# A change to a kernel

A Trainium2 kernel in Tile for eight cores. Each change is traced through the code before it is run; then its result is given, and at the end why.

## The inputs

From the reference program:

~~~python
D_MODEL = 1024
BATCH = 1
SEQ = 256
DEPTH = 2
N_MIXERS = 3
D_FF = 2816
RMS_EPS = 1e-6
S5_WIDTH = D_MODEL
S5_GROUP = 16
S5_GROUPS = S5_WIDTH // S5_GROUP
S5_STATE = 64
S5_CHUNK = 128
S5_DT_MIN = 1e-3
S5_DT_MAX = 1e-1
SB_HEAD_DIM = 64
SB_HEADS = D_MODEL // SB_HEAD_DIM
SB_BLOCK = 128
LRU_WIDTH = D_MODEL
LRU_BLOCK_WIDTH = 256
LRU_BLOCKS = LRU_WIDTH // LRU_BLOCK_WIDTH
LRU_CONV = 4
LRU_C = 8.0
N_S5 = len(range(0, DEPTH, N_MIXERS))
N_SB = len(range(1, DEPTH, N_MIXERS))
N_LRU = len(range(2, DEPTH, N_MIXERS))
kernel_name = "hybrid_s5_stickbreak_rglru_macaron"
~~~

The reference program's inputs, by name, type and shape, before any split over the cores:

~~~text
x: bfloat16 [1, 256, 1024]
ffn1_norm: bfloat16 [2, 1024]
ffn1_w_in: bfloat16 [2, 1024, 5632]
ffn1_w_out: bfloat16 [2, 2816, 1024]
mix_norm: bfloat16 [2, 1024]
ffn2_norm: bfloat16 [2, 1024]
ffn2_w_in: bfloat16 [2, 1024, 5632]
ffn2_w_out: bfloat16 [2, 2816, 1024]
final_norm: bfloat16 [1024]
s5_w_in: bfloat16 [1, 1024, 1024]
s5_lam_re: bfloat16 [1, 64, 64]
s5_lam_im: bfloat16 [1, 64, 64]
s5_log_dt: bfloat16 [1, 64]
s5_b_re: bfloat16 [1, 64, 64, 16]
s5_b_im: bfloat16 [1, 64, 64, 16]
s5_c_re: bfloat16 [1, 64, 16, 64]
s5_c_im: bfloat16 [1, 64, 16, 64]
s5_d: bfloat16 [1, 1024]
s5_w_out: bfloat16 [1, 1024, 2048]
sb_w_qkv: bfloat16 [1, 1024, 3072]
sb_w_out: bfloat16 [1, 1024, 1024]
lru_w_in: bfloat16 [0, 1024, 2048]
lru_conv_w: bfloat16 [0, 4, 1024]
lru_conv_b: bfloat16 [0, 1024]
lru_w_a: bfloat16 [0, 4, 256, 256]
lru_b_a: bfloat16 [0, 4, 256]
lru_w_x: bfloat16 [0, 4, 256, 256]
lru_b_x: bfloat16 [0, 4, 256]
lru_lambda: bfloat16 [0, 1024]
lru_w_out: bfloat16 [0, 1024, 1024]
~~~

## The kernel

This version passes the check below. Parts that the changes do not touch are left out, as marked.

~~~python
import math
from concourse import mybir
import concourse.bass as bass
AF = mybir.ActivationFunctionType
ALU = mybir.AluOpType
AX = mybir.AxisListType
BF = mybir.dt.bfloat16
F32 = mybir.dt.float32
ALL = ("core_a", "core_b", "hbm")
D = 1024
EPS = 1e-6
HT = 128
NEG = -1.0e30
MAGIC = 12582912.0
E_ = mybir.EngineType
ENG = {E_.PE, E_.SP, E_.DVE, E_.Activation, E_.Pool}
def input_shard_spec():
    return {
        "x": (None, None, ALL),
        "ffn1_norm": (None, ALL),
        "ffn2_norm": (None, ALL),
        "mix_norm": (None, ALL),
# ... lines 23 to 36 left out
def kernel(tc, ins, outs):
    nc = tc.nc
    out = outs[0]
    DEP = mybir.DependencyInfo(mybir.DependencyClass.Sync, mybir.DependencyReason.DATA)
    def after(later, earlier):
        if earlier is not None:
            tc.add_manual_dep(later.ins, earlier.ins.name, DEP, reason="pace loads")
    with tc.sbuf_pool(name="cst", bufs=1) as cp, tc.sbuf_pool(name="wrk", bufs=2) as wp, tc.psum_pool(
        name="ps", bufs=1
    ) as pp, tc.manual_schedule(engines=ENG):
        def sb(shape, dt, name):
            return cp.tile(shape, dt, name=name)
        def tmp(shape, dt, name, bufs=2):
            return wp.tile(shape, dt, name=name, tag=name, bufs=bufs)
        def big(shape, name):
            n = math.prod(shape[1:])
            t = wp.tile([128, 264], F32, name=name, tag="big", bufs=11)[:, :n]
            if len(shape) == 3:
                return t.rearrange("p (a b) -> p a b", a=shape[1])
            if len(shape) == 4:
                return t.rearrange("p (a b c) -> p a b c", a=shape[1], b=shape[2])
            return t
        def ps_mm(shape=(128, 2, 128), dt=F32):
            return pp.tile(list(shape), dt, name="mm", tag="mm", bufs=3)
        def ps_pt(shape=(128, 4, 128), dt=F32):
            return pp.tile(list(shape), dt, name="pt", tag="pt", bufs=2)
        def ps_sm(shape=(128, 128), dt=F32):
            return pp.tile(list(shape), dt, name="sm", tag="sm", bufs=2)
        def ps_st(shape=(128, 128), dt=F32):
            return pp.tile(list(shape), dt, name="st", tag="st", bufs=1)
# ... lines 67 to 82 left out
        G_F1, G_MX, G_F2, G_FIN = 0, 2, 4, 6
# ... lines 84 to 91 left out
        identf = sb([128, 128], F32, "identf")
# ... lines 93 to 95 left out
        identb = sb([128, 128], BF, "identb")
# ... lines 97 to 105 left out
        def table(func):
            nc.scalar.activation(out=dum[:], in_=nhalf[:], func=func)
        def warm(ps, n, w=512):
            for _ in range(n):
                nc.tensor.matmul(ps[:, 0:w], lhsT=dz[:, 0:128], rhs=dz[:, 0:w], start=True, stop=True)
# ... lines 111 to 130 left out
        def ld_wout(i, part):
            _, w, l = wsrc[i]
            if part == 0:
                return nc.sync.dma_start(
                    out=wout[i][:, 0:2, :], in_=w[l, 0:256, :].rearrange("(k p) f -> p k f", p=128)
                )
            return nc.sync.dma_start(out=wout[i][0:96, 2, :], in_=w[l, 256:352, :])
        def ld_cols(dst, src):
            return nc.sync.dma_start(out=dst, in_=src.rearrange("(k p) f -> p k f", p=128))
        def loads_ffn(i):
            return [(lambda g=g, h=h: ld_win(i, g, h)) for g in range(2) for h in range(2)] + [
                (lambda p=p: ld_wout(i, p)) for p in range(2)
            ]
        lre = sb([128, 4], BF, "lre")
        lim = sb([128, 4], BF, "lim")
        ldt = sb([128, 4], BF, "ldt")
        bre = sb([128, 4, 16], BF, "bre")
        bim = sb([128, 4, 16], BF, "bim")
        cre = sb([128, 2, 64], BF, "cre")
        cim = sb([128, 2, 64], BF, "cim")
        dsk = sb([128, 1], BF, "dsk")
        BL = sb([128, 2, 4, 4, 2, 16], BF, "p_BL")
        WX = sb([128, 2, 4, 4, 128], BF, "p_WX")
        def small_a():
            with nc.allow_non_contiguous_dma(reason="small"):
                for g in range(2):
                    nc.scalar.dma_start(
                        out=ldt[64 * g : 64 * g + 64, :],
                        in_=ins["s5_log_dt"][0].rearrange("(k g) -> g k", g=2)[g][None, :].broadcast_to([64, 4]),
# ... lines 160 to 162 left out
        def small_b():
            with nc.allow_non_contiguous_dma(reason="small"):
                for t, n in ((cre, "s5_c_re"), (cim, "s5_c_im")):
                    nc.gpsimd.dma_start(
                        out=t[:], in_=ins[n][0].rearrange("g h s -> (g h) s").unsqueeze(1).broadcast_to([128, 2, 64])
                    )
# ... lines 169 to 172 left out
        def small_d():
            with nc.allow_non_contiguous_dma(reason="small"):
                nc.sync.dma_start(out=gb[:, 2:4], in_=ins["mix_norm"].rearrange("l p -> p l"))
                nc.sync.dma_start(out=gb[:, 4:6], in_=ins["ffn2_norm"].rearrange("l p -> p l"))
                nc.sync.dma_start(out=gb[:, 6:7], in_=ins["final_norm"].rearrange("(p o) -> p o", o=1))
                nc.sync.dma_start(out=dsk[:], in_=ins["s5_d"][0].rearrange("(p o) -> p o", o=1))
        it = sb([128, 22], F32, "p_it")
        dec = sb([128, 8, 33], F32, "p_dec")
        mk = sb([128, 8], F32, "p_mk")
        def pool_consts():
            for lo, n, st_ in ((0, 5, 1), (5, 8, 4), (13, 9, 32)):
                nc.gpsimd.iota(
                    it[:, lo : lo + n],
                    pattern=[[st_, n]],
                    base=0,
                    channel_multiplier=0,
                    allow_small_or_imprecise_dtypes=True,
                )
            nc.gpsimd.memset(WX[:, 1].rearrange("p b c d -> p (b c d)"), 0.0)
        def pool_consts2():
            nc.gpsimd.affine_select(
                out=mk[:], in_=ones[:, 0:8], compare_op=ALU.is_ge, fill=0.0, base=0, pattern=[[-16, 8]], channel_multiplier=1
            )
            nc.gpsimd.affine_select(
                out=mk[:], in_=mk[:], compare_op=ALU.is_ge, fill=0.0, base=15, pattern=[[16, 8]], channel_multiplier=-1
            )
            nc.gpsimd.memset(dec[:], 0.0)
        def gains():
            nc.vector.tensor_copy(gf[:, 0:2], gb1[:])
# ... lines 202 to 204 left out
        for v in range(2):
            queue.append(lambda v=v: ld_cols(s5wout[:, v], ins["s5_w_out"][0, :, bass.ds(pid * 128 + D * v, 128)]))
        queue += loads_ffn(1) + loads_ffn(2)
        for v in range(3):
            queue.append(lambda v=v: ld_cols(wqkv[:, v], ins["sb_w_qkv"][0, :, bass.ds(pid * 128 + D * v, 128)]))
        queue.append(lambda: ld_cols(sbwo[:], ins["sb_w_out"][0]))
        queue += loads_ffn(3)
        def pace(gate, n):
            for _ in range(n):
                if queue:
                    after(queue.pop(0)(), gate)
# ... lines 216 to 218 left out
        ) as cc:
            sems = list(cc.sems)
            def allgather(dst, src):
                sem = sems.pop(0)
                inc = cc.remote_dma_broadcast_einops(dst, src, remote_sem=sem, repeat="R p f -> S p R f")
                cc.wait_inc(sem, inc, acquire=[dst])
            def alltoall(dst, src):
                sem = sems.pop(0)
                inc = cc.remote_dma_broadcast_einops(dst, src, remote_sem=sem, rearrange="R p S f -> S p R f")
                cc.wait_inc(sem, inc, acquire=[dst])
# ... lines 229 to 232 left out
            sqs = [None, None]
            def fin_a(s, dve=False):
                sq = tmp([128, HT], BF, "sq")
                if dve:
                    nc.vector.tensor_tensor(out=sq[:], in0=hP[s][:], in1=hP[s][:], op=ALU.mult)
                else:
                    nc.scalar.activation(out=sq[:], in_=hP[s][:], func=AF.Square)
                sqs[s] = sq
            def fin_b(s, name):
                st = ps_st()
                nc.tensor.matmul(st[:, 0:1], lhsT=sqs[s][:], rhs=onesb[:], start=True, stop=True)
                ms = sb([128, 1], F32, f"ms_{name}_{s}")
                i = nc.vector.tensor_copy(ms[:], st[:, 0:1])
                allgather(rs[name, s][:], ms[:])
                return i
            def fin_c(s, gnext):
                if gnext is not None:
                    t = tmp([128, HT], F32, "hgP", 4)
                    nc.scalar.activation(out=t[:], in_=hP[s][:], func=AF.Copy, scale=gf[:, gnext : gnext + 1])
                    hgP[s] = t
            def stats(s, name):
                a = tmp([128, 1], F32, "st_a", 4)
                nc.vector.tensor_reduce(out=a[:], in_=rs[name, s][:, :, 0], op=ALU.add, axis=AX.X)
                b = tmp([128, 1], F32, "st_b", 4)
                nc.vector.tensor_scalar(b[:], a[:], 1.0 / D, EPS, ALU.mult, ALU.add)
                r = tmp([128, 1], F32, "rstd", 4)
                nc.gpsimd.tensor_tensor(out=r[:], in0=b[:], in1=nhalf[:], op=ALU.pow)
                rstd[s] = r
            def bcast_r(s):
                st = ps_st()
                nc.tensor.matmul(
                    st[:], lhsT=rstd[s][:].broadcast_to([128, 128]), rhs=identf[:], start=True, stop=True
                )
                t = tmp([128, HT], F32, "rb", 4)
                nc.vector.tensor_copy(t[:], st[:])
                rb[s] = t
            class FFN:
                def __init__(self, i, src, name, gcur, gnext, tiles=None):
                    self.i, self.src, self.name, self.gcur, self.gnext = i, src, name, gcur, gnext
                    self.tiles = tiles or {}
                    self.act = [None, None]
                    self.part = {}
                def mm(self, s, c, gs=(0, 1)):
                    m = 128 if c < 2 else 96
                    if (s, c) not in self.tiles:
                        self.tiles[s, c] = ps_mm()
                    ps = self.tiles[s, c]
                    hall = rx[self.src, s]
                    for g in gs:
                        for k in range(8):
                            nc.tensor.matmul(
                                ps[:m, g, :],
                                lhsT=win[self.i][:, g, k, 128 * c : 128 * c + m],
                                rhs=hall[:, k, :],
                                start=k == 0,
                                stop=k == 7,
                                skip_group_check=True,
                            )
                def ev_a(self, s, c):
                    if self.act[s] is None:
                        self.act[s] = tmp([128, 3, HT], BF, "act", 3)
                    m = 128 if c < 2 else 96
                    tv = tmp([128, 2, HT], BF, "tv", 4)
                    nc.vector.tensor_tensor(
                        out=tv[:m],
                        in0=self.tiles[s, c][:m],
                        in1=rb[s][:m].unsqueeze(1).broadcast_to([m, 2, HT]),
                        op=ALU.mult,
                    )
                    sl = tmp([128, HT], BF, "sl", 4)
                    nc.scalar.activation(out=sl[:m], in_=tv[:m, 0, :], func=AF.Silu)
                    self.part[s, c] = (sl, tv)
                def ev_b(self, s, c):
                    m = 128 if c < 2 else 96
                    sl, tv = self.part[s, c]
                    nc.vector.tensor_tensor(out=self.act[s][:m, c, :], in0=sl[:m], in1=tv[:m, 1, :], op=ALU.mult)
                def out(self, s, mid=None, gap=None):
                    snd = tmp([128, 8, HT], BF, "psend", 2)
                    pts = [ps_pt(), ps_pt()]
                    def om(j, ks):
                        for k in ks:
                            kk = 128 if k < 2 else 96
                            nc.tensor.matmul(
                                pts[j // 4][:, j % 4, :],
                                lhsT=wout[self.i][:kk, k, 128 * j : 128 * j + 128],
                                rhs=self.act[s][:kk, k, :],
                                start=k == 0,
                                stop=k == 2,
                                skip_group_check=True,
                            )
                    om(0, (0, 1))
                    om(4, (0, 1))
                    om(0, (2,))
                    for j in range(1, 4):
                        om(j, range(3))
                    om(4, (2,))
                    last = None
                    for jj in range(2):
                        if jj == 1:
                            for j in range(5, 8):
                                om(j, range(3))
                        elif mid:
                            mid()
                        pt = pts[jj]
                        nc.scalar.copy(snd[:, 4 * jj : 4 * jj + 2, :], pt[:, 0:2, :])
                        last = nc.vector.tensor_copy(snd[:, 4 * jj + 2 : 4 * jj + 4, :], pt[:, 2:4, :])
                        if jj == 0 and gap:
                            gap()
                    alltoall(rx[self.name + "_p", s][:], snd[:])
                    return last
                def sum_a(self, s):
                    r = rx[self.name + "_p", s]
                    ps = ps_sm()
                    for k in range(8):
                        nc.tensor.matmul(ps[:], lhsT=identb[:], rhs=r[:, k, :], start=k == 0, stop=k == 7)
                    gcur = self.gcur
                    send = tmp([128, HT], BF, "send", 4)
                    nc.vector.scalar_tensor_tensor(
                        out=send[:], in0=ps[:], scalar=gh[:, gcur : gcur + 1], in1=hgP[s][:], op0=ALU.mult, op1=ALU.add
                    )
                    allgather(rx[self.name + "_h", s][:], send[:])
                    self.sps = ps
                def sum_b(self, s):
                    h = tmp([128, HT], F32, "hP", 4)
                    nc.vector.scalar_tensor_tensor(
                        out=h[:], in0=self.sps[:], scalar=0.5, in1=hP[s][:], op0=ALU.mult, op1=ALU.add
                    )
                    hP[s] = h
                    fin_a(s)
                    fin_c(s, self.gnext)
                def first(self, prev, prev_fin):
                    stats(0, self.src)
                    self.mm(0, 0)
                    self.mm(0, 1)
                    prev()
                    bcast_r(0)
                    self.ev_a(0, 0)
                    self.ev_a(0, 1)
                    self.ev_b(0, 0)
                    self.ev_b(0, 1)
                    self.mm(0, 2)
                    self.ev_a(0, 2)
                    prev_fin()
                    self.ev_b(0, 2)
                def rest(self, n):
                    pace(self.out(0, gap=lambda: stats(1, self.src)), n[0])
                    self.mm(1, 0)
                    bcast_r(1)
                    self.ev_a(1, 0)
                    self.mm(1, 1)
                    self.ev_a(1, 1)
                    self.ev_b(1, 0)
                    self.sum_a(0)
                    self.ev_b(1, 1)
                    self.sum_b(0)
                    self.mm(1, 2)
                    self.ev_a(1, 2)
                    self.ev_b(1, 2)
                    pace(self.out(1, mid=lambda: pace(fin_b(0, self.name + "_h"), n[1])), n[2])
                def tail(self):
                    self.sum_a(1)
                    self.sum_b(1)
                def tail_fin(self, n):
                    pace(fin_b(1, self.name + "_h"), n)
            S = {}
            def s5_setup_pre():
                V = nc.vector
                t1 = sb([128, 4], F32, "p_t1")
                t2 = sb([128, 4], F32, "p_t2")
                inv = sb([128, 4], F32, "p_inv")
                V.tensor_tensor(out=t1[:], in0=lre[:], in1=lre[:], op=ALU.mult)
                V.tensor_tensor(out=t2[:], in0=lim[:], in1=lim[:], op=ALU.mult)
                V.tensor_tensor(out=t1[:], in0=t1[:], in1=t2[:], op=ALU.add)
                V.reciprocal(inv[:], t1[:])
                ivr = sb([128, 4], F32, "p_ivr")
                ivi = sb([128, 4], F32, "p_ivi")
# ... lines 409 to 411 left out
            def s5_setup_0():
                V = nc.vector
# ... lines 414 to 447 left out
            def s5_setup_1():
                V = nc.vector
# ... lines 450 to 477 left out
            def s5_setup_2(part):
                V = nc.vector
                if part == 0:
                    sh4 = [128, 4, 4, 16]
                    ber = S["ber"][:].unsqueeze(3).broadcast_to(sh4)
                    bei = S["bei"][:].unsqueeze(3).broadcast_to(sh4)
                    br_ = bre[:].unsqueeze(1).broadcast_to(sh4)
                    bi_ = bim[:].unsqueeze(1).broadcast_to(sh4)
                    w = S["bw"] = [big(sh4, f"bb{i}") for i in range(4)]
                    V.tensor_tensor(out=w[0], in0=ber, in1=br_, op=ALU.mult)
                    V.tensor_tensor(out=w[1], in0=bei, in1=bi_, op=ALU.mult)
                    V.tensor_tensor(out=w[2], in0=ber, in1=bi_, op=ALU.mult)
                    V.tensor_tensor(out=w[3], in0=bei, in1=br_, op=ALU.mult)
                    return
                w = S["bw"]
                for g in range(2):
                    q = slice(64 * g, 64 * g + 64)
                    if part == 1:
                        V.tensor_tensor(out=BL[q, 0, :, :, g, :], in0=w[0][q], in1=w[1][q], op=ALU.subtract)
                    else:
                        V.tensor_tensor(out=BL[q, 1, :, :, g, :], in0=w[2][q], in1=w[3][q], op=ALU.add)
            def s5_setup_n():
                nc.scalar.activation(out=S["sinp"][:, 1], in_=S["sinp"][:, 0], func=AF.Copy, scale=-1.0)
            def s5_setup_t():
                V = nc.gpsimd
# ... lines 503 to 515 left out
                def v(x):
                    return x.rearrange("p k (a b) -> p k a b", b=8)
                V.tensor_tensor(out=t[0][:], in0=A(0), in1=B(1), op=ALU.mult)
                V.tensor_tensor(out=t[1][:], in0=A(1), in1=B(0), op=ALU.mult)
                V.tensor_tensor(out=v(sinp[:, 0]), in0=t[0][:], in1=t[1][:], op=ALU.add)
                V.tensor_tensor(out=t[0][:], in0=A(1), in1=B(1), op=ALU.mult)
                V.tensor_tensor(out=t[1][:], in0=A(0), in1=B(0), op=ALU.mult)
                V.tensor_tensor(out=v(cos[:]), in0=t[0][:], in1=t[1][:], op=ALU.subtract)
                S["cos"], S["sinp"], S["dec"] = cos, sinp, dec
            S["WX"] = WX
            def s5_setup_m():
                par = sb([128, 2], F32, "p_par")
                km = sb([128, 4], F32, "p_km")
                nc.vector.tensor_reduce(out=par[:], in_=mk[:].rearrange("p (k q) -> p q k", q=2), op=ALU.add, axis=AX.X)
                nc.vector.tensor_reduce(out=km[:], in_=mk[:].rearrange("p (k q) -> p k q", q=2), op=ALU.add, axis=AX.X)
                S.update(par=par, km=km)
            wxp = []
            def s5_setup_b(j):
                if True:
                    pt = ps_mm([128, 4, 128], BF)
                    for t in range(4):
                        nc.tensor.transpose(pt[:, t, :], BL[:, j, 3 - t].rearrange("p k g h -> p (k g h)"), identb[:])
                    wxp.append(pt)
            def s5_setup_w(j):
                for k in range(4):
                    q = slice(32 * k, 32 * k + 32)
                    if j == 0:
                        nc.scalar.copy(WX[q, j, :, k, :], wxp[j][q])
                    else:
                        nc.vector.tensor_copy(WX[q, j, :, k, :], wxp[j][q])
            cms = []
            def s5_setup_cm():
                for j, c in enumerate((cre, cim)):
                    cm = sb([128, 2, 64], BF, f"p_cm{j}")
                    nc.vector.tensor_tensor(
                        out=cm[:], in0=c[:], in1=S["par"][:].unsqueeze(2).broadcast_to([128, 2, 64]), op=ALU.mult
                    )
                    cms.append(cm)
            def s5_setup_c():
                CT = []
                for j in range(2):
                    pt = ps_sm([128, 128], BF)
                    nc.tensor.transpose(pt[:], cms[j][:].rearrange("p a b -> p (a b)"), identb[:])
                    t = sb([128, 4, 32], BF, f"p_CT{j}")
                    nc.scalar.copy(t[:].rearrange("p a b -> p (a b)"), pt[:])
                    CT.append(t)
                nct = sb([128, 4, 32], BF, "p_nct")
                nc.scalar.activation(out=nct[:], in_=CT[1][:], func=AF.Copy, scale=-1.0)
                S["CT"], S["nct"] = CT, nct
            def s5_setup_k():
                V = nc.vector
                CT = S["CT"]
                nct, km = S["nct"], S["km"]
                KD = sb([128, 4, 128], BF, "p_KD")
                dd = big([128, 128], "p_dd")
                dskf = sb([128, 1], F32, "p_dskf")
                nc.gpsimd.tensor_copy(dskf[:], dsk[:])
                nc.gpsimd.tensor_scalar(dd, identf[:], dskf[:], None, ALU.mult)
                pk = ps_pt()
                for d in range(4):
                    for j, c in enumerate((CT[0], nct)):
                        nc.tensor.matmul(
                            pk[:, d, :],
                            lhsT=BL[:, j, d].rearrange("p k g h -> p (k g h)"),
                            rhs=c[:].rearrange("p a b -> p (a b)"),
                            start=j == 0,
                            stop=j == 1,
                        )
                kt = big([128, 128], "p_kt")
                V.tensor_tensor(
                    out=kt.rearrange("p (k m) -> p k m", m=32),
                    in0=pk[:, 0, :].rearrange("p (k m) -> p k m", m=32),
                    in1=km[:].unsqueeze(2).broadcast_to([128, 4, 32]),
                    op=ALU.mult,
                )
                V.tensor_tensor(out=KD[:, 0, :], in0=kt, in1=dd, op=ALU.add)
                V.tensor_tensor(
                    out=KD[:, 1:4, :].rearrange("p d (k m) -> p d k m", m=32),
                    in0=pk[:, 1:4, :].rearrange("p d (k m) -> p d k m", m=32),
                    in1=km[:].unsqueeze(1).unsqueeze(3).broadcast_to([128, 3, 4, 32]),
                    op=ALU.mult,
                )
                S["KD"] = KD
            def s5_setup_d(h):
                V = nc.vector
                CT = S["CT"]
                if h == 0:
                    S["VV"] = sb([128, 2, 4, 4, 32], BF, "p_VV")
                VV = S["VV"]
                sv = [128, 2, 4, 32]
                if True:
                    q = slice(2 * h, 2 * h + 2)
                    lrv = S["lr"][:, 2 * h + 1 : 2 * h + 3, :].unsqueeze(3).broadcast_to(sv)
                    liv = S["li"][:, 2 * h + 1 : 2 * h + 3, :].unsqueeze(3).broadcast_to(sv)
                    ct = [CT[j][:].unsqueeze(1).broadcast_to(sv) for j in range(2)]
                    v = [big(sv, f"vv{i}") for i in range(4)]
                    nct = S["nct"][:].unsqueeze(1).broadcast_to(sv)
                    P_ = nc.gpsimd
                    P_.tensor_tensor(out=v[0], in0=lrv, in1=ct[0], op=ALU.mult)
                    P_.tensor_tensor(out=v[1], in0=liv, in1=ct[1], op=ALU.mult)
                    P_.tensor_tensor(out=VV[:, 0, q], in0=v[0], in1=v[1], op=ALU.subtract)
                    P_.tensor_tensor(out=v[2], in0=lrv, in1=nct, op=ALU.mult)
                    P_.tensor_tensor(out=v[3], in0=liv, in1=ct[0], op=ALU.mult)
                    P_.tensor_tensor(out=VV[:, 1, q], in0=v[2], in1=v[3], op=ALU.subtract)
            us = [None, None]
            sst = [None, None]
            ws = [None, None]
            def s5_u(s, src):
                hall = rx[src, s]
                ps = ps_sm()
                for k in range(8):
                    nc.tensor.matmul(ps[:], lhsT=s5win[:, k, :], rhs=hall[:, k, :], start=k == 0, stop=k == 7)
                bcast_r(s)
                u = tmp([128, 4, 32], BF, "u")
                nc.vector.tensor_tensor(
                    out=u[:].rearrange("p t c -> p c t"),
                    in0=ps[:].rearrange("p (c t) -> p c t", t=4),
                    in1=rb[s][:].rearrange("p (c t) -> p c t", t=4),
                    op=ALU.mult,
                )
                us[s] = u
            xis = [None, None]
            def s5_xa(s):
                u = us[s]
                px = ps_mm()
                for j in range(2):
                    for k in range(4):
                        for t in range(4):
                            nc.tensor.matmul(
                                px[:, j, 32 * k : 32 * k + 32],
                                lhsT=WX[:, j, t, k, :],
                                rhs=u[:, t, :],
                                start=t == 0,
                                stop=t == 3,
                            )
                c0 = 32 * s
                sh = [128, 2, 4, 32]
                cosn = S["cos"][:, :, c0 + 1 : c0 + 33]
                sinn = S["sinp"][:, :, :, c0 + 1 : c0 + 33]
                a = big(sh, "ra")
                b = big(sh, "rbb")
                xi = big([128, 2, 4, 33], "xs")
                pxv = px[:].rearrange("p j (k c) -> p j k c", k=4)
                nc.vector.tensor_tensor(out=a, in0=pxv, in1=cosn.unsqueeze(1).broadcast_to(sh), op=ALU.mult)
                nc.vector.tensor_tensor(out=b, in0=pxv[:, ::-1], in1=sinn, op=ALU.mult)
                nc.vector.tensor_tensor(out=xi[:, :, :, 1:33], in0=a, in1=b, op=ALU.add)
                xis[s] = xi
            def s5_xs(s):
                xi = xis[s]
                if s == 0:
                    nc.vector.memset(xi[:, :, :, 0], 0.0)
                else:
                    nc.vector.tensor_copy(xi[:, :, :, 0], ws[0][:, :, :, 32])
                w = big([128, 2, 4, 33], "wst")
                nc.vector.tensor_tensor_scan(
                    w[:].rearrange("p a b c -> p (a b c)"),
                    S["dec"][:].rearrange("p a b -> p (a b)"),
                    xi[:].rearrange("p a b c -> p (a b c)"),
                    0.0,
                    ALU.mult,
                    ALU.add,
                )
                ws[s] = w
            def s5_xu(s):
                w = ws[s]
                c0 = 32 * s
                sh = [128, 2, 4, 32]
                cosc = S["cos"][:, :, c0 : c0 + 32]
                sinc = S["sinp"][:, :, :, c0 : c0 + 32]
                st = tmp(sh, BF, "sst")
                a2 = big(sh, "ra2")
                b2 = big(sh, "rb2")
                nc.vector.tensor_tensor(out=a2, in0=w[:, :, :, 0:32], in1=cosc.unsqueeze(1).broadcast_to(sh), op=ALU.mult)
                nc.vector.tensor_tensor(out=b2, in0=w[:, ::-1, :, 0:32], in1=sinc, op=ALU.mult)
                nc.vector.tensor_tensor(out=st[:], in0=a2, in1=b2, op=ALU.subtract)
                sst[s] = st
            def s5_y(s, name):
                u, st = us[s], sst[s]
                py = ps_mm([128, 4, 32])
                for d in range(4):
                    nc.tensor.matmul(
                        py[:, d:4, :], lhsT=S["KD"][:, d, :], rhs=u[:, 0 : 4 - d, :], start=d == 0, stop=False, skip_group_check=True
                    )
                for t in range(4):
                    for j in range(2):
                        for k in range(4):
                            nc.tensor.matmul(
                                py[32 * k : 32 * k + 32, t, :],
                                lhsT=S["VV"][:, j, t, k, :],
                                rhs=st[:, j, k, :],
                                start=False,
                                stop=(t == 3 and j == 1),
                                tile_position=(0, 32 * k),
                                skip_group_check=True,
                            )
                z = tmp([128, HT], BF, "z")
                i = nc.scalar.activation(
                    out=z[:].rearrange("p (c t) -> p c t", t=4),
                    in_=py[:].rearrange("p t c -> p c t"),
                    func=AF.Gelu_apprx_tanh,
                )
                allgather(rx[name + "_p", s][:], z[:])
                return i
            def s5_out(s, name, gcur, gnext):
                zall = rx[name + "_p", s]
                ps = ps_mm()
                for v in (1, 0):
                    for k in range(8):
                        nc.tensor.matmul(
                            ps[:, v, :], lhsT=s5wout[:, v, k, :], rhs=zall[:, k, :], start=k == 0, stop=k == 7
                        )
                tg = tmp([128, HT], F32, "tg")
                nc.scalar.activation(out=tg[:], in_=ps[:, 1, :], func=AF.Tanh, scale=0.5)
                t1 = tmp([128, HT], F32, "t1")
                nc.vector.scalar_tensor_tensor(
                    out=t1[:], in0=tg[:], scalar=1.0, in1=ps[:, 0, :], op0=ALU.add, op1=ALU.mult
                )
                send = tmp([128, HT], BF, "send", 4)
                i = nc.vector.scalar_tensor_tensor(
                    out=send[:], in0=t1[:], scalar=gh[:, gcur : gcur + 1], in1=hgP[s][:], op0=ALU.mult, op1=ALU.add
                )
                allgather(rx[name + "_h", s][:], send[:])
                h = tmp([128, HT], F32, "hP", 4)
                nc.vector.scalar_tensor_tensor(
                    out=h[:], in0=t1[:], scalar=0.5, in1=hP[s][:], op0=ALU.mult, op1=ALU.add
                )
                hP[s] = h
                fin_a(s)
                fin_c(s, gnext)
                return i
            kT = sb([128, 256], BF, "kT")
            vt = sb([128, 2, 128], BF, "vt")
            qT = [None, None]
            wts = [None, None]
            zer = sb([128, 256], F32, "zer")
            nc.gpsimd.memset(zer[:], 0.0)
            mneg = sb([128, 128], BF, "mneg")
            def att_setup():
                m = sb([128, 128], F32, "mnegf")
                nc.gpsimd.memset(m[:], NEG)
                nc.gpsimd.affine_select(
                    out=m[:], in_=m[:], compare_op=ALU.is_ge, fill=0.0, base=0, pattern=[[1, 128]], channel_multiplier=-1
                )
                nc.gpsimd.tensor_copy(mneg[:], m[:])
            def att_qkv(s, src):
                hall = rx[src, s]
                ps = ps_mm()
                for v in range(2):
                    for k in range(8):
# ... lines 765 to 777 left out
            def att_l(s):
                nk = 128 * (s + 1)
                pls = []
                for hd in range(2):
                    q = slice(64 * hd, 64 * hd + 64)
                    pl = ps_mm([128, 256])
                    nc.tensor.matmul(pl[:, 0:nk], lhsT=qT[s][q, :], rhs=kT[q, 0:nk], start=True, stop=False, skip_group_check=True)
                    nc.tensor.matmul(
                        pl[:, nk - 128 : nk], lhsT=identb[:], rhs=mneg[:], start=False, stop=True, skip_group_check=True
                    )
                    pls.append(pl)
                for hd in range(2):
                    kp = big([128, 257], "kp")
                    nc.gpsimd.memset(kp[:, nk : nk + 1], 1.0)
                    nc.scalar.activation(out=kp[:, 0:nk], in_=pls[hd][:, 0:nk], func=AF.Sigmoid, scale=-0.125)
                    aw[s, hd] = [kp]
                for hd in range(2):
                    sg = tmp([128, 256], BF, "sg")
                    nc.scalar.activation(out=sg[:, 0:nk], in_=pls[hd][:, 0:nk], func=AF.Sigmoid, scale=0.125)
                    aw[s, hd].append(sg)
                wts[s] = []
            def att_s(s, hd):
                nk = 128 * (s + 1)
                kp, sg = aw[s, hd]
                P = tmp([128, 256], BF, "P")
                nc.vector.tensor_tensor_scan(
                    P[:, 0:nk][:, ::-1], kp[:, 1 : nk + 1][:, ::-1], zer[:, 0:nk], 1.0, ALU.mult, ALU.add
                )
                w = tmp([128, 256], BF, "w", 4)
                nc.vector.tensor_tensor(out=w[:, 0:nk], in0=sg[:, 0:nk], in1=P[:, 0:nk], op=ALU.mult)
                wts[s].append(w)
            def att_o(s, name):
                nb = s + 1
                pt = ps_pt([128, 4, 128], BF)
                for hd in range(2):
                    for b in range(nb):
                        nc.tensor.transpose(pt[:, hd * nb + b, :], wts[s][hd][:, 128 * b : 128 * b + 128], identb[:])
                wT = tmp([128, 4, 128], BF, "wT")
                for hd in range(2):
                    o_, i_ = wT[:, hd * nb : hd * nb + nb, :], pt[:, hd * nb : hd * nb + nb, :]
                    if hd == 0:
                        nc.vector.tensor_copy(o_, i_)
                    else:
                        nc.scalar.copy(o_, i_)
                po = ps_sm()
                for hd in range(2):
                    q = slice(64 * hd, 64 * hd + 64)
                    for b in range(nb):
                        nc.tensor.matmul(
                            po[q, :],
                            lhsT=vt[:, b, q],
                            rhs=wT[:, hd * nb + b, :],
                            start=b == 0,
                            stop=b == nb - 1,
                            tile_position=(0, 64 * hd),
                        )
                o = tmp([128, HT], BF, "o")
                i = nc.vector.tensor_copy(o[:], po[:])
                allgather(rx[name + "_p", s][:], o[:])
                return i
            def att_out(s, name, gcur, gnext):
                oall = rx[name + "_p", s]
                ps = ps_sm()
                for k in range(8):
                    nc.tensor.matmul(ps[:], lhsT=sbwo[:, k, :], rhs=oall[:, k, :], start=k == 0, stop=k == 7)
                send = tmp([128, HT], BF, "send", 4)
                i = nc.vector.scalar_tensor_tensor(
                    out=send[:], in0=ps[:], scalar=gf[:, gcur : gcur + 1], in1=hgP[s][:], op0=ALU.mult, op1=ALU.add
                )
                allgather(rx[name + "_h", s][:], send[:])
                h = tmp([128, HT], F32, "hP", 4)
                nc.vector.tensor_tensor(out=h[:], in0=ps[:], in1=hP[s][:], op=ALU.add)
                hP[s] = h
                fin_a(s)
                fin_c(s, gnext)
                return i
            def final(s, src):
                hall = rx[src, s]
                pt = ps_pt([128, 8, 128], BF)
                for k in range(8):
                    nc.tensor.transpose(pt[:, k, :], hall[:, k, :], identb[:])
                ob = tmp([128, 8, 128], BF, "psend", 2)
                nc.vector.tensor_scalar(ob[:, 0:4], pt[:, 0:4], rstd[s][:], None, ALU.mult)
                nc.scalar.activation(out=ob[:, 4:8], in_=pt[:, 4:8], func=AF.Copy, scale=rstd[s][:])
                nc.sync.dma_start(
                    out=out[0, 128 * s : 128 * s + 128, :].rearrange("t (k f) -> t k f", k=8), in_=ob[:]
                )
            small_a()
            table(AF.Exp)
            wps = ps_st((128, 512))
            warm(wps, 3)
            nc.vector.memset(BL[:], 0.0)
            nc.vector.memset(WX[:, 0].rearrange("p b c d -> p (b c d)"), 0.0)
            nc.vector.tensor_copy(gx[:], gb1[:, 0:1])
            gl = loads_ffn(0)
            for f in gl[:2]:
                f()
            pts = []
            for s in range(2):
                pt = ps_sm([128, 128], BF)
                nc.tensor.transpose(pt[:], xin[:, s, :], identb[:])
                send = tmp([128, HT], BF, "send", 4)
                snd1 = nc.vector.tensor_scalar(send[:], pt[:], gx[:], None, ALU.mult)
                allgather(rx["x", s][:], send[:])
                pts.append(pt)
            for s in range(2):
                h = tmp([128, HT], F32, "hP", 4)
                nc.vector.tensor_copy(h[:], pts[s][:])
                hP[s] = h
                fin_a(s, dve=True)
            after(gl[2](), snd1)
            wps = ps_mm((128, 512))
            for s in range(2):
                ms1 = fin_b(s, "x")
            warm(wps, 4)
            after(gl[3](), ms1)
            small_c()
            for f in gl[4:]:
                f()
            small_d()
            ld_cols(s5win[:], ins["s5_w_in"][0])
            pool_consts()
            small_b()
            pool_consts2()
            f0 = FFN(0, "x", "f0", G_MX, G_F2)
            f0.tiles = {(0, c): (ps_pt((128, 2, 128)) if c < 2 else ps_sm((128, 2, 128))) for c in range(3)}
            s5_setup_pre()
            stats(0, "x")
            stats(1, "x")
            s5_setup_0()
            for s in range(2):
                for c in range(3):
                    f0.mm(s, c, (0,))
            bcast_r(0)
            bcast_r(1)
            s5_setup_1()
            table(AF.Silu)
            s5_setup_m()
            s5_setup_t()
            f0.mm(0, 0, (1,))
            f0.ev_a(0, 0)
            f0.mm(0, 1, (1,))
            f0.ev_a(0, 1)
            f0.ev_b(0, 0)
            f0.mm(0, 2, (1,))
            f0.ev_b(0, 1)
            f0.ev_a(0, 2)
            s5_setup_cm()
            f0.ev_b(0, 2)
            f0.mm(1, 0, (1,))
            f0.ev_a(1, 0)
            s5_setup_c()
            f0.out(0)
            f0.mm(1, 1, (1,))
            f0.ev_b(1, 0)
            f0.ev_a(1, 1)
            s5_setup_d(0)
            f0.mm(1, 2, (1,))
            f0.ev_b(1, 1)
            f0.ev_a(1, 2)
            gains()
            f0.ev_b(1, 2)
            fin_c(0, G_MX)
            fin_c(1, G_MX)
            s5_setup_2(0)
            pace(f0.out(1, gap=lambda: s5_setup_2(1)), 1)
            f0.sum_a(0)
            f0.sum_b(0)
            s5_setup_b(0)
            s5_setup_2(2)
            s5_setup_n()
            s5_setup_b(1)
            s5_setup_w(0)
            fin_b(0, "f0_h")
            f0.sum_a(1)
            f0.sum_b(1)
            s5_setup_k()
            s5_setup_w(1)
            table(AF.Gelu_apprx_tanh)
            stats(0, "f0_h")
            s5_u(0, "f0_h")
            pace(fin_b(1, "f0_h"), 4)
            s5_setup_d(1)
            s5_xa(0)
            stats(1, "f0_h")
            s5_xs(0)
            s5_u(1, "f0_h")
            s5_xu(0)
            s5_xa(1)
            pace(s5_y(0, "s5"), 1)
            s5_xs(1)
            s5_xu(1)
            s5_out(0, "s5", G_F2, G_F1 + 1)
            pace(s5_y(1, "s5"), 2)
            table(AF.Silu)
            pace(fin_b(0, "s5_h"), 1)
            att_setup()
            f1 = FFN(1, "s5_h", "f1", G_F1 + 1, G_MX + 1)
            f1.first(lambda: s5_out(1, "s5", G_F2, G_F1 + 1), lambda: pace(fin_b(1, "s5_h"), 2))
            f1.rest((1, 1, 1))
            f2 = FFN(2, "f1_h", "f2", G_MX + 1, G_F2 + 1)
            f2.first(f1.tail, lambda: f1.tail_fin(2))
            f2.rest((1, 1, 1))
            table(AF.Sigmoid)
            stats(0, "f2_h")
            att_qkv(0, "f2_h")
            f2.sum_a(1)
            att_l(0)
            f2.sum_b(1)
            att_s(0, 0)
            f2.tail_fin(2)
            att_s(0, 1)
            stats(1, "f2_h")
            pace(att_o(0, "sb"), 1)
            att_qkv(1, "f2_h")
            att_l(1)
            table(AF.Silu)
            att_s(1, 0)
            att_out(0, "sb", G_F2 + 1, G_FIN)
            att_s(1, 1)
            pace(fin_b(0, "sb_h"), 1)
            pace(att_o(1, "sb"), 1)
            pace(None, 99)
            f3 = FFN(3, "sb_h", "f3", G_FIN, None)
            f3.first(lambda: att_out(1, "sb", G_F2 + 1, G_FIN), lambda: fin_b(1, "sb_h"))
            f3.rest((0, 0, 0))
            stats(0, "f3_h")
            final(0, "f3_h")
            f3.tail()
            f3.tail_fin(0)
            stats(1, "f3_h")
            final(1, "f3_h")
~~~

## The check

Each version is built for the chip and then run in the instruction-level simulator with its race detector on. The run must end, and the outputs must be finite and agree with the reference within bounds. A version can fail by a data race, a semaphore race, a deadlock, NaN or inf, wrong values, a read of memory that it has not written, or a refusal by the build. The simulator fills memory that was never written with NaN and refuses most reads of bytes that still belong to an earlier tile. Tile gives a tile its slot at its first write; tiles of one tag take their slots in the order in which the code first writes them, while other ready work may be reordered; a deadlock over slots is found when the kernel is built.

## Change 1, to the kernel above

~~~diff
--- before.py
+++ after.py
@@ -150,7 +150,7 @@
         cim = sb([128, 2, 64], BF, "cim")
         dsk = sb([128, 1], BF, "dsk")
         BL = sb([128, 2, 4, 4, 2, 16], BF, "p_BL")
-        WX = sb([128, 2, 4, 4, 128], BF, "p_WX")
+        WX = sb([128, 2, 4, 128], BF, "p_WX")
         def small_a():
             with nc.allow_non_contiguous_dma(reason="small"):
                 for g in range(2):
@@ -188,7 +188,6 @@
                     channel_multiplier=0,
                     allow_small_or_imprecise_dtypes=True,
                 )
-            nc.gpsimd.memset(WX[:, 1].rearrange("p b c d -> p (b c d)"), 0.0)
         def pool_consts2():
             nc.gpsimd.affine_select(
                 out=mk[:], in_=ones[:, 0:8], compare_op=ALU.is_ge, fill=0.0, base=0, pattern=[[-16, 8]], channel_multiplier=1
@@ -360,15 +359,16 @@
                     hP[s] = h
                     fin_a(s)
                     fin_c(s, self.gnext)
-                def first(self, prev, prev_fin):
+                def first(self, prev_a, prev_b, prev_fin):
                     stats(0, self.src)
                     self.mm(0, 0)
                     self.mm(0, 1)
-                    prev()
                     bcast_r(0)
                     self.ev_a(0, 0)
+                    prev_a()
                     self.ev_a(0, 1)
                     self.ev_b(0, 0)
+                    prev_b()
                     self.ev_b(0, 1)
                     self.mm(0, 2)
                     self.ev_a(0, 2)
@@ -389,9 +389,6 @@
                     self.ev_a(1, 2)
                     self.ev_b(1, 2)
                     pace(self.out(1, mid=lambda: pace(fin_b(0, self.name + "_h"), n[1])), n[2])
-                def tail(self):
-                    self.sum_a(1)
-                    self.sum_b(1)
                 def tail_fin(self, n):
                     pace(fin_b(1, self.name + "_h"), n)
             S = {}
@@ -531,18 +528,19 @@
                 S.update(par=par, km=km)
             wxp = []
             def s5_setup_b(j):
-                if True:
-                    pt = ps_mm([128, 4, 128], BF)
-                    for t in range(4):
-                        nc.tensor.transpose(pt[:, t, :], BL[:, j, 3 - t].rearrange("p k g h -> p (k g h)"), identb[:])
-                    wxp.append(pt)
-            def s5_setup_w(j):
-                for k in range(4):
-                    q = slice(32 * k, 32 * k + 32)
-                    if j == 0:
-                        nc.scalar.copy(WX[q, j, :, k, :], wxp[j][q])
-                    else:
-                        nc.vector.tensor_copy(WX[q, j, :, k, :], wxp[j][q])
+                pt = ps_mm([128, 4, 128], BF)
+                for t in range(4):
+                    nc.tensor.transpose(pt[:, t, :], BL[:, j, 3 - t].rearrange("p k g h -> p (k g h)"), identb[:])
+                if j == 0:
+                    nc.scalar.copy(WX[:, j], pt[:])
+                else:
+                    nc.vector.tensor_copy(WX[:, j], pt[:])
+            def s5_setup_dd():
+                dd = sb([128, 128], F32, "p_dd")
+                dskf = sb([128, 1], F32, "p_dskf")
+                nc.gpsimd.tensor_copy(dskf[:], dsk[:])
+                nc.gpsimd.tensor_scalar(dd[:], identf[:], dskf[:], None, ALU.mult)
+                S["dd"] = dd
             cms = []
             def s5_setup_cm():
                 for j, c in enumerate((cre, cim)):
@@ -567,10 +565,7 @@
                 CT = S["CT"]
                 nct, km = S["nct"], S["km"]
                 KD = sb([128, 4, 128], BF, "p_KD")
-                dd = big([128, 128], "p_dd")
-                dskf = sb([128, 1], F32, "p_dskf")
-                nc.gpsimd.tensor_copy(dskf[:], dsk[:])
-                nc.gpsimd.tensor_scalar(dd, identf[:], dskf[:], None, ALU.mult)
+                dd = S["dd"]
                 pk = ps_pt()
                 for d in range(4):
                     for j, c in enumerate((CT[0], nct)):
@@ -588,7 +583,7 @@
                     in1=km[:].unsqueeze(2).broadcast_to([128, 4, 32]),
                     op=ALU.mult,
                 )
-                V.tensor_tensor(out=KD[:, 0, :], in0=kt, in1=dd, op=ALU.add)
+                V.tensor_tensor(out=KD[:, 0, :], in0=kt, in1=dd[:], op=ALU.add)
                 V.tensor_tensor(
                     out=KD[:, 1:4, :].rearrange("p d (k m) -> p d k m", m=32),
                     in0=pk[:, 1:4, :].rearrange("p d (k m) -> p d k m", m=32),
@@ -620,20 +615,26 @@
             us = [None, None]
             sst = [None, None]
             ws = [None, None]
-            def s5_u(s, src):
+            ups = [None, None]
+            def s5_u_mm(s, src):
                 hall = rx[src, s]
                 ps = ps_sm()
                 for k in range(8):
                     nc.tensor.matmul(ps[:], lhsT=s5win[:, k, :], rhs=hall[:, k, :], start=k == 0, stop=k == 7)
+                ups[s] = ps
+            def s5_u_ev(s):
                 bcast_r(s)
                 u = tmp([128, 4, 32], BF, "u")
                 nc.vector.tensor_tensor(
                     out=u[:].rearrange("p t c -> p c t"),
-                    in0=ps[:].rearrange("p (c t) -> p c t", t=4),
+                    in0=ups[s][:].rearrange("p (c t) -> p c t", t=4),
                     in1=rb[s][:].rearrange("p (c t) -> p c t", t=4),
                     op=ALU.mult,
                 )
                 us[s] = u
+            def s5_u(s, src):
+                s5_u_mm(s, src)
+                s5_u_ev(s)
             xis = [None, None]
             def s5_xa(s):
                 u = us[s]
@@ -643,10 +644,12 @@
                         for t in range(4):
                             nc.tensor.matmul(
                                 px[:, j, 32 * k : 32 * k + 32],
-                                lhsT=WX[:, j, t, k, :],
-                                rhs=u[:, t, :],
+                                lhsT=WX[32 * k : 32 * k + 32, j, t, :],
+                                rhs=u[32 * k : 32 * k + 32, t, :],
                                 start=t == 0,
                                 stop=t == 3,
+                                tile_position=(32 * k, 0),
+                                skip_group_check=True,
                             )
                 c0 = 32 * s
                 sh = [128, 2, 4, 32]
@@ -716,7 +719,8 @@
                 )
                 allgather(rx[name + "_p", s][:], z[:])
                 return i
-            def s5_out(s, name, gcur, gnext):
+            lastps = [None]
+            def s5_out(s, name, gcur):
                 zall = rx[name + "_p", s]
                 ps = ps_mm()
                 for v in (1, 0):
@@ -735,14 +739,15 @@
                     out=send[:], in0=t1[:], scalar=gh[:, gcur : gcur + 1], in1=hgP[s][:], op0=ALU.mult, op1=ALU.add
                 )
                 allgather(rx[name + "_h", s][:], send[:])
+                lastps[0] = t1
+            def s5_out_b(s, gnext):
                 h = tmp([128, HT], F32, "hP", 4)
                 nc.vector.scalar_tensor_tensor(
-                    out=h[:], in0=t1[:], scalar=0.5, in1=hP[s][:], op0=ALU.mult, op1=ALU.add
+                    out=h[:], in0=lastps[0][:], scalar=0.5, in1=hP[s][:], op0=ALU.mult, op1=ALU.add
                 )
                 hP[s] = h
                 fin_a(s)
                 fin_c(s, gnext)
-                return i
             kT = sb([128, 256], BF, "kT")
             vt = sb([128, 2, 128], BF, "vt")
             qT = [None, None]
@@ -835,7 +840,7 @@
                 i = nc.vector.tensor_copy(o[:], po[:])
                 allgather(rx[name + "_p", s][:], o[:])
                 return i
-            def att_out(s, name, gcur, gnext):
+            def att_out(s, name, gcur):
                 oall = rx[name + "_p", s]
                 ps = ps_sm()
                 for k in range(8):
@@ -845,12 +850,13 @@
                     out=send[:], in0=ps[:], scalar=gf[:, gcur : gcur + 1], in1=hgP[s][:], op0=ALU.mult, op1=ALU.add
                 )
                 allgather(rx[name + "_h", s][:], send[:])
+                lastps[0] = ps
+            def att_out_b(s, gnext):
                 h = tmp([128, HT], F32, "hP", 4)
-                nc.vector.tensor_tensor(out=h[:], in0=ps[:], in1=hP[s][:], op=ALU.add)
+                nc.vector.tensor_tensor(out=h[:], in0=lastps[0][:], in1=hP[s][:], op=ALU.add)
                 hP[s] = h
                 fin_a(s)
                 fin_c(s, gnext)
-                return i
             def final(s, src):
                 hall = rx[src, s]
                 pt = ps_pt([128, 8, 128], BF)
@@ -867,7 +873,6 @@
             wps = ps_st((128, 512))
             warm(wps, 3)
             nc.vector.memset(BL[:], 0.0)
-            nc.vector.memset(WX[:, 0].rearrange("p b c d -> p (b c d)"), 0.0)
             nc.vector.tensor_copy(gx[:], gb1[:, 0:1])
             gl = loads_ffn(0)
             for f in gl[:2]:
@@ -914,6 +919,7 @@
             table(AF.Silu)
             s5_setup_m()
             s5_setup_t()
+            s5_setup_dd()
             f0.mm(0, 0, (1,))
             f0.ev_a(0, 0)
             f0.mm(0, 1, (1,))
@@ -940,43 +946,47 @@
             fin_c(0, G_MX)
             fin_c(1, G_MX)
             s5_setup_2(0)
-            pace(f0.out(1, gap=lambda: s5_setup_2(1)), 1)
+            f0.out(1, gap=lambda: s5_setup_2(1))
+            s5_setup_d(1)
             f0.sum_a(0)
             f0.sum_b(0)
             s5_setup_b(0)
             s5_setup_2(2)
             s5_setup_n()
             s5_setup_b(1)
-            s5_setup_w(0)
-            fin_b(0, "f0_h")
+            pace(fin_b(0, "f0_h"), 1)
             f0.sum_a(1)
             f0.sum_b(1)
-            s5_setup_k()
-            s5_setup_w(1)
             table(AF.Gelu_apprx_tanh)
             stats(0, "f0_h")
+            s5_setup_k()
             s5_u(0, "f0_h")
             pace(fin_b(1, "f0_h"), 4)
-            s5_setup_d(1)
             s5_xa(0)
             stats(1, "f0_h")
             s5_xs(0)
-            s5_u(1, "f0_h")
+            s5_u_mm(1, "f0_h")
             s5_xu(0)
+            s5_u_ev(1)
+            pace(s5_y(0, "s5"), 1)
             s5_xa(1)
-            pace(s5_y(0, "s5"), 1)
             s5_xs(1)
             s5_xu(1)
-            s5_out(0, "s5", G_F2, G_F1 + 1)
+            s5_out(0, "s5", G_F2)
             pace(s5_y(1, "s5"), 2)
             table(AF.Silu)
+            s5_out_b(0, G_F1 + 1)
             pace(fin_b(0, "s5_h"), 1)
             att_setup()
             f1 = FFN(1, "s5_h", "f1", G_F1 + 1, G_MX + 1)
-            f1.first(lambda: s5_out(1, "s5", G_F2, G_F1 + 1), lambda: pace(fin_b(1, "s5_h"), 2))
+            f1.first(
+                lambda: s5_out(1, "s5", G_F2),
+                lambda: s5_out_b(1, G_F1 + 1),
+                lambda: pace(fin_b(1, "s5_h"), 2),
+            )
             f1.rest((1, 1, 1))
             f2 = FFN(2, "f1_h", "f2", G_MX + 1, G_F2 + 1)
-            f2.first(f1.tail, lambda: f1.tail_fin(2))
+            f2.first(lambda: f1.sum_a(1), lambda: f1.sum_b(1), lambda: f1.tail_fin(2))
             f2.rest((1, 1, 1))
             table(AF.Sigmoid)
             stats(0, "f2_h")
@@ -993,17 +1003,23 @@
             att_l(1)
             table(AF.Silu)
             att_s(1, 0)
-            att_out(0, "sb", G_F2 + 1, G_FIN)
+            att_out(0, "sb", G_F2 + 1)
+            att_out_b(0, G_FIN)
             att_s(1, 1)
             pace(fin_b(0, "sb_h"), 1)
             pace(att_o(1, "sb"), 1)
             pace(None, 99)
             f3 = FFN(3, "sb_h", "f3", G_FIN, None)
-            f3.first(lambda: att_out(1, "sb", G_F2 + 1, G_FIN), lambda: fin_b(1, "sb_h"))
+            f3.first(
+                lambda: att_out(1, "sb", G_F2 + 1),
+                lambda: att_out_b(1, G_FIN),
+                lambda: fin_b(1, "sb_h"),
+            )
             f3.rest((0, 0, 0))
             stats(0, "f3_h")
             final(0, "f3_h")
-            f3.tail()
+            f3.sum_a(1)
+            f3.sum_b(1)
             f3.tail_fin(0)
             stats(1, "f3_h")
             final(1, "f3_h")
~~~

### Trace

1. The diff, hunk by hunk.
- `WX` goes from `[128, 2, 4, 4, 128]` to `[128, 2, 4, 128]` BF; its Pool memset (half 1) and Vector memset (half 0) are removed.
- `FFN.first` takes `prev_a, prev_b, prev_fin`; `tail` is removed.
- `s5_setup_b` transposes and evacuates whole; `s5_setup_w` is removed. PSUM tag mm.
- `s5_setup_dd` is new; `dd` moves from tag big to an own SBUF tile.
- `s5_u` is split into `s5_u_mm` and `s5_u_ev` (PSUM tag sm, list `ups`).
- `s5_xa` uses 32-partition operands with `tile_position=(32 * k, 0)`; its output is still `px`, tag mm.
- `s5_out` and `att_out` are split through `lastps`.
- In the main sequence, `s5_setup_d(1)` and `s5_setup_dd` come earlier, `s5_setup_k` and `s5_xa(1)` later, and one `pace` gate moves.

2. WX coverage. Who writes every byte now that the memsets are gone? `nc.scalar.copy(WX[:, j], pt[:])` for j=0 and `nc.vector.tensor_copy(WX[:, j], pt[:])` for j=1 each write `[128, 4, 128]`, the whole half. `pt` is `[128, 4, 128]` BF, 1024 bytes, filled by four transposes t=0..3. Both copies read PSUM as bf16 and write SBUF, which both engines may do. They precede `s5_xa(0)`. Nothing is left unwritten.

3. WX values. The old operand `WX[:, j, t, k, :]` was nonzero only on partitions 32k..32k+31, where it held `wxp[j][q]` at t. The new `WX[32 * k : 32 * k + 32, j, t, :]` with `u[32 * k : 32 * k + 32, t, :]` contracts the same 32 rows and drops products with zero. For k=0, 2 and 3 the starts are 0, 64 and 96, and the row position equals the operand start. M is 128 columns, K is 32, N is 32. The arithmetic is the same.

4. BL feeding. `s5_setup_2(1)`, the gap of `f0.out(1, ...)`, writes `BL[q, 0]` before `s5_setup_b(0)`; `s5_setup_2(2)` writes `BL[q, 1]` before `s5_setup_b(1)`. The zeros outside come from the kept `nc.vector.memset(BL[:], 0.0)`. This is in order.

5. Tag big, 11 slots. `s5_setup_d(0)` takes 4, `s5_setup_2(0)` takes 4, `s5_setup_d(1)` takes 4. The twelfth tile can need the slot of the first `vv` of d(0), whose reader is an earlier Pool instruction. w[2] and w[3] are still live at d(1), but they are among the latest eight tiles, so nothing waits on them. Then come `kt`, and a, b, xs, wst, ra2, rb2 for s=0 and a, b, xs, wst for s=1. From a(0) to wst(1) is ten tiles, so no tile up to wst(1) has to wait for the slot of `ws[0]`. How many big tiles the left-out setup parts hold is not shown. No cycle appears in the printed part.

6. Early d(1). It needs `S["lr"]`, `S["li"]` (written in left-out setup lines before d(0), which also reads them), `CT`, `nct` from `s5_setup_c`, and `S["VV"]`, created at h==0. All precede it. `s5_y(0)` reads VV later.

7. dd. `s5_setup_dd` runs after `small_d()`, which loads `dsk`; `identf` exists. `S["dd"]` is set before `s5_setup_k`. The operands are SBUF on Pool. SBUF use falls: WX shrinks by 6144 bytes and dd adds 512.

8. sm tag, 2 slots. `s5_u_mm(1)` keeps its tile across `s5_xu(0)` until `s5_u_ev(1)`. Nothing else of tag sm is first written between. `bcast_r(1)` uses tag st, which is copied out at once, and `rstd[1]` comes from `stats(1, "f0_h")` before. `u` has two buffers for two tiles.

9. mm tag, 3 slots. px(0), py(0), px(1), `s5_out(0)`, py(1) are each read out before three later ones. In `f1.first`, mm(0,0) and mm(0,1) hold two, `s5_out(1)` takes the third, and mm(0,2) can reuse the slot freed by ev_a(0,0), which stands earlier. No slot cycle.

10. lastps. `s5_out(0)` sets t1; `s5_out_b(0, ...)` runs before `s5_out(1)` overwrites the entry. `att_out(0)` is followed at once by `att_out_b(0)`; for s=1, only `ev_a(0, 1)` and `ev_b(0, 0)` stand between, and neither takes an sm tile. `f1.sum_b(1)` reads `self.sps` from `f1.sum_a(1)`. `hgP[s]` is read by the send before `fin_c` replaces it. In `att_out_b`, one input is PSUM and one SBUF, so the one-PSUM-input limit on VectorE holds.

11. Order of fin. `fin_b(0, "s5_h")` follows `s5_out_b(0)`, so `sqs[0]` is fresh; `prev_fin()` follows `prev_b()`. The queue is popped 1 then 4 times before `s5_out(0)`, so both s5wout halves are issued. Each removed return value (`s5_out`, `att_out`) had no user. Each `allgather` still pops a semaphore once per call.

12. PSUM in `s5_xa`. `px = ps_mm()` is `(128, 2, 128)` F32: 2·128·4 = 1024 bytes, one bank. Trips for j=0: k=0, t=0..3 write `px[:, 0, 0:32]` from row tile (0,0); k=1 writes `px[:, 0, 32:64]` from row tile (32,0); k=2 goes to 64:96, k=3 to 96:128 from (96,0). Then j=1, k=0 writes `px[:, 1, 0:32]`. Every output spans all four quadrants of that one bank.

13. Does an accumulation bit break first? Group (j,k) opens with `start=t == 0`, which clears bits over the bank, but each earlier group has had its t=3 matmul issued. Within one group all four matmuls use the same row tile, so sums are kept. No wrong accumulation follows in program order.

14. Does anything keep k=0, t=3 from overlapping k=1, t=0? The two use different row groups. The Trainium skill's TensorE page says that matmuls in distinct row groups run concurrently, starts about 4 ns apart. Its PSUM page says different row tiles may not access one PSUM bank at the same time, that software must synchronise them, and that two such writes into one bank × quadrant raise `PSUM_COLLISION`, with the error at 4 or more fp32 columns per matmul; here there are 32.

15. Is a wait inserted between them? The instructions are consecutive on TensorE with no other engine between, and Tile gives two TensorE instructions queue order only, which does not suffice across row tiles. Completion in program order does not separate the writes in time either. The older code used all 128 rows for each matmul, so it had no different row tiles. `skip_group_check=True` relaxes a group check and inserts no wait.

16. Contrast with other tiled writes. `s5_y` uses `tile_position=(0, 32 * k)`, column tiles on disjoint quadrants, which may share a bank. `att_l` takes 64-row slices, yet each head has its own `ps_mm` tile. Only the new `s5_xa` puts four row tiles into one bank.

17. Weighing. Slots, values, coverage and ordering of the moved code close. The remaining fault is the unsynchronised writes of different row tiles into `px`'s bank, at the three k changes for each j and at the j change, in both `s5_xa(0)` and `s5_xa(1)`. The forecast is a PSUM bank conflict at the first k change of `s5_xa(0)`. The doubt is whether the detector models concurrency between row tiles; if it follows queue order only, the values agree and the version would pass.

Verdict before the run: it fails with a data race (chance of passing: 42 in 100).

### Result

The version failed with a data race.

~~~text
concourse.bass_interp.WorkerRaceCondition: Worker process crashed during simulation: 1 (exit code 1), 2 (exit code 1), 3 (exit code 1), 4 (exit code 1), 5 (exit code 1), 6 (exit code 1), 7 (exit code 1), 8 (exit code 1)
Worker 1 raised bass_rust.PsumBankConflict: PSUM bank conflict (core 0): PE WRITE(mm_729) and the earlier PE WRITE(mm_729) both use PSUM bank 3, partitions 0-31, and nothing orders them: the earlier instruction is PE instruction #409 and engine PE is only synchronized with PE instructions through #399. PSUM collision: two Tensor Engine matmuls from different row tiles (stationary operands at SBUF partitions 0 and 32, tiling mode 32x128) write the same PSUM bank quadrant (partitions 0-127 and 0-127) without ordering. The PE array runs different row tiles of one tiling mode concurrently; on trn2 [cut]
Prior Instruction I-733 :  PE Matmult out=[dt.float32@mm_729_set:[[256, 128], [1, 32]]] in=[dt.bfloat16@u_717_set+96:[[128, 32], [1, 32]], dt.bfloat16@p_WX_189_set+384:[[1024, 32], [1, 128]]] start_tensor_calc=False stop_tensor_calc=True tile_size=(32, 128) tile_position=(0, 0) ldweights=False  layer=timed_kernel
Current Instruction I-734 :  PE Matmult out=[dt.float32@mm_729_set+32:[[256, 128], [1, 32]]] in=[dt.bfloat16@u_717_set+4096:[[128, 32], [1, 32]], dt.bfloat16@p_WX_189_set+32768:[[1024, 32], [1, 128]]] start_tensor_calc=True stop_tensor_calc=False tile_size=(32, 128) tile_position=(32, 0) ldweights=False  layer=timed_kernel
Prior Instruction Traceback:
File "kernel.py", line 965, in kernel
s5_xa(0)
File "kernel.py", line 645, in s5_xa
nc.tensor.matmul(
~~~

## Trying a fix

Steps 14 and 15 found this. I-733 at tile_position (0, 0) and I-734 at (32, 0) both write mm_729 in bank 3; the earlier write is PE #409, synchronization reaches #399, and the message is then cut. Masking u allows all 128 rows with compact WX.

~~~diff
--- before.py
+++ after.py
@@ -639,17 +639,21 @@
             def s5_xa(s):
                 u = us[s]
+                ub = tmp([128, 4, 4, 32], BF, "ub")
+                nc.vector.tensor_tensor(
+                    out=ub[:],
+                    in0=u[:].unsqueeze(2).broadcast_to([128, 4, 4, 32]),
+                    in1=S["km"][:].unsqueeze(1).unsqueeze(3).broadcast_to([128, 4, 4, 32]),
+                    op=ALU.mult,
+                )
                 px = ps_mm()
                 for j in range(2):
-                    for k in range(4):
-                        for t in range(4):
-                            nc.tensor.matmul(
-                                px[:, j, 32 * k : 32 * k + 32],
-                                lhsT=WX[32 * k : 32 * k + 32, j, t, :],
-                                rhs=u[32 * k : 32 * k + 32, t, :],
-                                start=t == 0,
-                                stop=t == 3,
-                                tile_position=(32 * k, 0),
-                                skip_group_check=True,
-                            )
+                    for t in range(4):
+                        nc.tensor.matmul(
+                            px[:, j, :],
+                            lhsT=WX[:, j, t, :],
+                            rhs=ub[:, t].rearrange("p k c -> p (k c)"),
+                            start=t == 0,
+                            stop=t == 3,
+                        )
                 c0 = 32 * s
                 sh = [128, 2, 4, 32]
~~~

Each matmul now uses all 128 rows, so no two row tiles meet in the bank. The km mask is 1 on partitions 32k to 32k+31 and zero elsewhere, so the sums stay the same in eight matmuls instead of 32. Two ub buffers cost 2048 bytes per partition, below the 6144 saved in WX, and PSUM use is unchanged. The remaining risk is a second fault in the moved code after s5_xa(0), which the first run never reached. Chance of passing: 87 in 100.

The patched version passed the check.

The run confirms that full-row matmuls on compact `WX` remove the conflict with values within bounds; the patched version was not run on a chip. The patch cures the fault: one row tile remains, no wait is added. It gives up overlap between row tiles and adds one Vector multiply and one `ub` tile per `s5_xa`. That `km` is exactly 1 in its block rests on the left-out fill of `ones`. No printed line shows another place to mend.

## Why change 1 failed

The deciding rule is in the message and in the Trainium skill's PSUM page: different row tiles may not write one bank at once, and software must order them. Before the change, `lhsT=WX[:, j, t, k, :]` with `rhs=u[:, t, :]` used all 128 rows, so queue order sufficed. A chip would be harmed: the page measures status 1004 for such writes. This kernel on a chip: not run.

The trace in hindsight. Steps 12, 14 and 15 decided it and hold: one bank, distinct row tiles, queue order only. Step 13 also holds, but it rules out only wrong accumulation in program order, not writes at the same time.

Step 11's count of pops is short by one: `pace(s5_y(0, "s5"), 1)` also stands before `s5_out(0, "s5", G_F2)`, so the pops are 1, 4 and 1; its conclusion that both `s5wout` halves are issued still holds.

Step 17's doubt is settled: the detector models concurrent row tiles. Step 5 left open how many big tiles the left-out setup lines hold, and step 6 leaned on such lines for `S["lr"]` and `S["li"]`. The patched version keeps the compact `WX` and the moved code, and it passed, so no slot deadlock or ordering fault showed there.

To carry over. When matmuls are cut into row tiles, as by `tile_position=(32 * k, 0)`, check that no two matmuls from different row tiles of one tiling mode write the same PSUM bank and quadrant with nothing but queue order between them, whether or not they are consecutive, since queue order does not separate them.
